# Splitting half of the down-projection weights with an accumulating DMA, and the buffering of the split weight tiles

A Trainium2 kernel in Tile, reviewed for correctness before it was run.

## The reference

~~~python
import jax, jax.numpy as jnp
from jax import lax
import numpy as np
D_MODEL = 2048
BATCH = 1
SEQ = 256
DEPTH = 1
HEAD_DIM = 128
N_HEADS_DIL = 8
N_HEADS_SB = 8
DIL_PATTERNS = ((128, 1), (512, 4), (2048, 16))
BLOCK = 128
ROT_DIM = HEAD_DIM // 4
ROPE_THETA = 500000.0
D_FF = 4 * D_MODEL
PLE_DIM = 256
EPS = 1e-6
W_DIL = N_HEADS_DIL * HEAD_DIM
W_SB = N_HEADS_SB * HEAD_DIM
D_IN = 3 * W_DIL + 3 * W_SB + 2 * D_MODEL
kernel_name = "hybrid_dilated_stickbreaking_gated_block"
def rmsnorm(x, g):
    xf = x.astype(jnp.float32)
    y = xf * lax.rsqrt(jnp.mean(xf * xf, axis=-1, keepdims=True) + EPS)
    return (y * g.astype(jnp.float32)).astype(x.dtype)
def partial_rope(x, pos):
    half = ROT_DIM // 2
    inv = ROPE_THETA ** (-jnp.arange(0, ROT_DIM, 2, dtype=jnp.float32) / ROT_DIM)
    ang = pos[:, None] * inv[None, :]
    cos = jnp.cos(ang)[None, :, None, :]
    sin = jnp.sin(ang)[None, :, None, :]
    xr = x[..., :ROT_DIM].astype(jnp.float32)
    x1, x2 = xr[..., :half], xr[..., half:]
    rot = jnp.concatenate([x1 * cos - x2 * sin, x2 * cos + x1 * sin], axis=-1)
    return jnp.concatenate([rot.astype(x.dtype), x[..., ROT_DIM:]], axis=-1)
def dilated_window(q, k, v, window, dilation):
    B, S, H, Dh = q.shape
    W = window // dilation
    assert W <= BLOCK
    M = S // dilation
    Mp = -(-M // BLOCK) * BLOCK
    nb = Mp // BLOCK
    def to_blocks(t):
        t = t.astype(jnp.float32).reshape(B, M, dilation, H, Dh).transpose(0, 2, 3, 1, 4)
        t = jnp.pad(t, ((0, 0), (0, 0), (0, 0), (0, Mp - M), (0, 0)))
        return t.reshape(B, dilation, H, nb, BLOCK, Dh)
    qb, kb, vb = to_blocks(q), to_blocks(k), to_blocks(v)
    def with_prev(t):
        prev = jnp.pad(t, ((0, 0), (0, 0), (0, 0), (1, 0), (0, 0), (0, 0)))[:, :, :, :-1]
        return jnp.concatenate([prev, t], axis=-2)
    kw, vw = with_prev(kb), with_prev(vb)
    s = jnp.einsum('bdhnqe,bdhnke->bdhnqk', qb, kw) * (HEAD_DIM ** -0.5)
    n_i = jnp.arange(nb)[:, None, None]
    q_i = jnp.arange(BLOCK)[None, :, None]
    k_i = jnp.arange(2 * BLOCK)[None, None, :]
    dist = BLOCK + q_i - k_i
    valid = (dist >= 0) & (dist <= W) & ((n_i > 0) | (k_i >= BLOCK))
    s = jnp.where(valid, s, -jnp.inf)
    m = jnp.max(s, axis=-1, keepdims=True)
    e = jnp.exp(s - m)
    den = jnp.sum(e, axis=-1, keepdims=True)
    o = jnp.einsum('bdhnqk,bdhnke->bdhnqe', e, vw) / den
    lse = (m + jnp.log(den))[..., 0]
    o = o.reshape(B, dilation, H, Mp, Dh)[:, :, :, :M].transpose(0, 3, 1, 2, 4).reshape(B, S, H, Dh)
    lse = lse.reshape(B, dilation, H, Mp)[:, :, :, :M].transpose(0, 3, 1, 2).reshape(B, S, H)
    return o, lse
def dilated_mixture(q, k, v):
    outs, lses = [], []
    for window, dilation in DIL_PATTERNS:
        o, l = dilated_window(q, k, v, window, dilation)
        outs.append(o)
        lses.append(l)
    o = jnp.stack(outs, axis=0)
    w = jax.nn.softmax(jnp.stack(lses, axis=0), axis=0)
    return jnp.sum(w[..., None] * o, axis=0)
def stick_breaking(q, k, v):
    B, S, H, Dh = q.shape
    nq = S // BLOCK
    qf = q.astype(jnp.float32).transpose(0, 2, 1, 3)
    kf = k.astype(jnp.float32).transpose(0, 2, 1, 3)
    vf = v.astype(jnp.float32).transpose(0, 2, 1, 3)
    qblocks = qf.reshape(B, H, nq, BLOCK, Dh).transpose(2, 0, 1, 3, 4)
    key_pos = jnp.arange(S)
    def one_block(args):
        qb, n = args
        z = jnp.einsum('bhqe,bhke->bhqk', qb, kf) * (HEAD_DIM ** -0.5)
        q_pos = n * BLOCK + jnp.arange(BLOCK)
        causal = key_pos[None, :] < q_pos[:, None]
        log_1mb = jnp.where(causal, jax.nn.log_sigmoid(-z), 0.0)
        after = lax.cumsum(log_1mb, axis=3, reverse=True) - log_1mb
        a = jnp.where(causal, jnp.exp(jax.nn.log_sigmoid(z) + after), 0.0)
        return jnp.einsum('bhqk,bhke->bhqe', a, vf)
    o = lax.map(one_block, (qblocks, jnp.arange(nq)))
    return o.transpose(1, 0, 3, 2, 4).reshape(B, S, H, Dh)
def setup_inputs(seed: int = 0) -> dict:
    key = jax.random.key(seed)
    ks = jax.random.split(key, 16)
    def w(k, shape, fan_in):
        return jax.random.normal(k, shape, jnp.float32) * (fan_in ** -0.5)
    def gain(k, shape):
        return 1.0 + 0.05 * jax.random.normal(k, shape, jnp.float32)
    return {
        "x": jax.random.normal(ks[0], (BATCH, SEQ, D_MODEL), jnp.float32),
        "p": jax.random.normal(ks[1], (DEPTH, BATCH, SEQ, PLE_DIM), jnp.float32),
        "g_mix": gain(ks[2], (DEPTH, D_MODEL)),
        "w_in": w(ks[3], (DEPTH, D_MODEL, D_IN), D_MODEL),
        "qn_gain": gain(ks[4], (DEPTH, HEAD_DIM)),
        "kn_gain": gain(ks[5], (DEPTH, HEAD_DIM)),
        "w_branch_a": w(ks[6], (DEPTH, W_DIL, D_MODEL), W_DIL),
        "w_branch_b": w(ks[7], (DEPTH, W_SB, D_MODEL), W_SB),
        "w_out": w(ks[8], (DEPTH, D_MODEL, D_MODEL), D_MODEL),
        "g_mlp": gain(ks[9], (DEPTH, D_MODEL)),
        "w_up": w(ks[10], (DEPTH, D_MODEL, D_FF), D_MODEL),
        "w_down": w(ks[11], (DEPTH, D_FF, D_MODEL), D_FF),
        "g_ple": gain(ks[12], (DEPTH, D_MODEL)),
        "w_ple_gate": w(ks[13], (DEPTH, D_MODEL, D_MODEL), D_MODEL),
        "w_ple_proj": w(ks[14], (DEPTH, PLE_DIM, D_MODEL), PLE_DIM),
    }
def reference(x, p, g_mix, w_in, qn_gain, kn_gain, w_branch_a, w_branch_b, w_out,
              g_mlp, w_up, w_down, g_ple, w_ple_gate, w_ple_proj):
    B, S, _ = x.shape
    pos = jnp.arange(S, dtype=jnp.float32)
    splits = np.cumsum([W_DIL, W_DIL, W_DIL, W_SB, W_SB, W_SB, D_MODEL])
    for i in range(DEPTH):
        h = rmsnorm(x, g_mix[i])
        proj = h @ w_in[i]
        qa, ka, va, qb, kb, vb, ga, gb = jnp.split(proj, splits, axis=-1)
        qa = qa.reshape(B, S, N_HEADS_DIL, HEAD_DIM)
        ka = ka.reshape(B, S, N_HEADS_DIL, HEAD_DIM)
        va = va.reshape(B, S, N_HEADS_DIL, HEAD_DIM)
        qa = partial_rope(rmsnorm(qa, qn_gain[i]), pos)
        ka = partial_rope(rmsnorm(ka, kn_gain[i]), pos)
        ya = dilated_mixture(qa, ka, va).astype(x.dtype).reshape(B, S, W_DIL)
        qb = qb.reshape(B, S, N_HEADS_SB, HEAD_DIM)
        kb = kb.reshape(B, S, N_HEADS_SB, HEAD_DIM)
        vb = vb.reshape(B, S, N_HEADS_SB, HEAD_DIM)
        yb = stick_breaking(qb, kb, vb).astype(x.dtype).reshape(B, S, W_SB)
        merged = jax.nn.sigmoid(ga) * (ya @ w_branch_a[i]) + jax.nn.sigmoid(gb) * (yb @ w_branch_b[i])
        x = x + merged @ w_out[i]
        hm = rmsnorm(x, g_mlp[i])
        x = x + jnp.square(jax.nn.relu(hm @ w_up[i])) @ w_down[i]
        hp = rmsnorm(x, g_ple[i])
        x = x + (p[i] @ w_ple_proj[i]) * jax.nn.sigmoid(hp @ w_ple_gate[i])
    return x
_drawn_inputs = setup_inputs
def setup_inputs(seed=0):
    import zlib
    import numpy as np
    out = dict(_drawn_inputs(seed))
    spreads = {}
    factors = {'qn_gain': 8.0, 'kn_gain': 8.0, 'g_ple': 24.015}
    for name, (base, spread) in spreads.items():
        noise = np.random.default_rng([zlib.crc32(name.encode()), seed]).standard_normal(out[name].shape)
        drawn = base * np.exp(spread * noise) if base else spread * noise
        out[name] = __import__('jax').numpy.asarray(drawn.astype(out[name].dtype))
    for name, factor in factors.items():
        out[name] = (out[name] * factor).astype(out[name].dtype)
    return out
~~~

## The kernel before

This version passed the check below.

~~~python
import math
from contextlib import ExitStack
import numpy as np
import concourse.bass as bass
import concourse.tile as tile
from concourse import mybir
from concourse._compat import with_exitstack
F32 = mybir.dt.float32
F32R = mybir.dt.float32r
AF = mybir.ActivationFunctionType
ALU = mybir.AluOpType
AX = mybir.AxisListType
PSUM = bass.MemoryType.PSUM
P = 128
T = 256
D = 2048
DT = D // P
DFF = 8192
NH = 8
DH = 128
ROT = 32
HALF = ROT // 2
EPS = 1e-6
SCALE = DH ** -0.5
NEG = -1e30
PATTERNS = ((128, 1), (512, 4), (2048, 16))
C_ID, C_ONES, C_TRI, C_LOGC, C_SBM, C_COS, C_SIN = 0, 128, 256, 384, 768, 1152, 1184
C_END = 1216
WARM = 1
def shape_constants():
    c = np.zeros((P, C_END), np.float32)
    c[:, C_ID:C_ID + P] = np.eye(P)
    c[:, C_ONES:C_ONES + P] = 1.0
    i = np.arange(P)
    c[:, C_TRI:C_TRI + P] = i[:, None] >= i[None, :]
    t, s = np.arange(T)[:, None], np.arange(T)[None, :]
    count = np.zeros((T, T), np.int64)
    for window, dil in PATTERNS:
        count += (t >= s) & (t - s <= window) & ((t - s) % dil == 0)
    logc = np.where(count > 0, np.log(np.maximum(count, 1)), NEG)
    c[:, C_LOGC:C_LOGC + P] = logc[:P, :P]
    c[:, C_LOGC + P:C_LOGC + 3 * P] = logc[P:]
    later = np.where(s.T < t.T, 0.0, NEG)
    c[:, C_SBM:C_SBM + T] = later[:P]
    c[:, C_SBM + T:C_SBM + T + P] = later[P:, P:]
    inv = (500000.0 ** (-np.arange(0, ROT, 2) / ROT)).astype(np.float32)
    ang = (np.arange(T, dtype=np.float32)[:, None] * inv[None, :]).astype(np.float64)
    for tt in range(2):
        c[:, C_COS + tt * HALF:C_COS + (tt + 1) * HALF] = np.cos(ang[tt * P:(tt + 1) * P])
        c[:, C_SIN + tt * HALF:C_SIN + (tt + 1) * HALF] = np.sin(ang[tt * P:(tt + 1) * P])
    return c
@with_exitstack
def layer_kernel(ctx: ExitStack, tc: tile.TileContext, xt, pt, gains, qkg, cst,
                 wa, wb, wba, wbb, wo, wup, wdn, wpg, wpp, out):
    nc = tc.nc
    const = ctx.enter_context(tc.tile_pool(name="const", bufs=1))
    blk = ctx.enter_context(tc.tile_pool(name="blk", bufs=15))
    wts = ctx.enter_context(tc.tile_pool(name="wts", bufs=3))
    work = ctx.enter_context(tc.tile_pool(name="work", bufs=2))
    W1, W2 = 8, 7
    psum = ctx.enter_context(tc.tile_pool(name="psum", bufs=4, space=PSUM))
    def block(shape, dtype, name):
        return blk.tile(shape, dtype, tag="blk", name=name)
    def bank(tag):
        return psum.tile([P, 512], F32, tag=tag, name=f"ps_{tag}")
    def split(hi, lo, src, scale=None):
        if scale is None:
            nc.scalar.activation(hi, src, AF.Copy)
            nc.vector.tensor_tensor(lo, src, hi.bitcast(F32), op=ALU.subtract)
        else:
            nc.scalar.activation(hi, src, AF.Copy, scale=scale)
            nc.vector.scalar_tensor_tensor(lo, src, scale, hi.bitcast(F32),
                                           op0=ALU.mult, op1=ALU.subtract)
    def load(src, nk, cols):
        raw = wts.tile([P, nk, cols], F32, tag="raw", name="raw")
        nc.sync.dma_start(raw.rearrange("p k c -> p (k c)"), src)
        return raw
    def split_weights(raw, nk, cols, step=None):
        step = step or 1024 // cols
        parts = []
        for k0 in range(0, nk, step):
            n = min(step, nk - k0)
            wh = wts.tile([P, n, cols], F32R, tag="wh", name="wh")
            wl = wts.tile([P, n, cols], F32R, tag="wl", name="wl")
            split(wh, wl, raw[:, k0:k0 + n, :])
            parts += [(wh[:, i, :], wl[:, i, :]) for i in range(n)]
        return parts
    def weights(src, nk, cols):
        return split_weights(load(src, nk, cols), nk, cols)
    clock = [0.0]
    pending = []
    def later(us, fn, *args):
        pending.append((clock[0] + us, len(pending), fn, args))
    def advance(us):
        clock[0] += us
        while True:
            due = [e for e in pending if e[0] <= clock[0]]
            if not due:
                return
            e = min(due, key=lambda e: e[:2])
            pending.remove(e)
            e[2](*e[3])
    def flat(a):
        return a.rearrange("p a t -> p (a t)")
    def group_t(chunks, rhs, tag="mm"):
        ps = [bank(tag) for _ in range(2)]
        last, kt = len(rhs) - 1, 0
        for src in chunks:
            for wh, wl in src if isinstance(src, list) else weights(src, 8, 256):
                for j in range(2):
                    c = slice(j * P, (j + 1) * P)
                    nc.tensor.matmul(ps[j], wh[:, c], flat(rhs[kt]), start=kt == 0, stop=False)
                    nc.tensor.matmul(ps[j][:, :T], wl[:, c], rhs[kt][:, 0, :], start=False,
                                     stop=kt == last)
                kt += 1
                advance(0.65)
        return ps
    def group_m(chunks, lhs, load=lambda src: weights(src, 4, 512)):
        ps = [bank("mm") for _ in range(2)]
        last, kt = len(lhs) - 1, 0
        for src in chunks:
            for wh, wl in load(src):
                for tt in range(2):
                    t = slice(tt * P, (tt + 1) * P)
                    nc.tensor.matmul(ps[tt], lhs[kt][:, 0, t], wh, start=kt == 0, stop=False)
                    nc.tensor.matmul(ps[tt], lhs[kt][:, 0, t], wl, start=False, stop=False)
                    nc.tensor.matmul(ps[tt], lhs[kt][:, 1, t], wh, start=False, stop=kt == last)
                kt += 1
                advance(1.3)
        return ps
    def halves(ps):
        t = work.tile([P, T], F32, tag="w1", name="ev", bufs=W1)
        s = work.tile([P, T], F32, tag="w1", name="es", bufs=W1)
        nc.scalar.activation(t, ps[:, T:], AF.Copy)
        nc.vector.tensor_tensor(s, ps[:, :T], t, op=ALU.add)
        return s
    def rsqrt(y, v, n):
        s = work.tile([P, n], F32, tag=f"rs{n}", name="rs_s", bufs=1)
        nc.scalar.activation(s, v, AF.Sqrt)
        nc.vector.reciprocal(y, s)
        nc.vector.tensor_tensor(s, y, y, op=ALU.mult)
        nc.vector.tensor_tensor(s, s, v, op=ALU.mult)
        nc.vector.tensor_scalar(s, s, -0.5, 1.5, op0=ALU.mult, op1=ALU.add)
        nc.vector.tensor_tensor(y, y, s, op=ALU.mult)
    def norm_rows(sq, tag):
        ps = bank("at")
        nc.tensor.matmul(ps[:, :T], ones, sq, start=True, stop=True)
        v = work.tile([P, T], F32, tag="w1", name="nv", bufs=W1)
        nc.vector.tensor_scalar(v, ps[:, :T], 1.0 / D, EPS, op0=ALU.mult, op1=ALU.add)
        rb = work.tile([P, T], F32, tag="rb", name=tag, bufs=1)
        rsqrt(rb, v, T)
        return rb
    x = [block([P, 8, T], F32, f"x{i}") for i in range(2)]
    gn = const.tile([P, 3, DT], F32, name="gn")
    nc.scalar.dma_start(gn, gains)
    warm = work.tile([P, 512], F32, tag="w2", name="warm", bufs=W2)
    nc.vector.memset(warm, 0.0)
    for _ in range(WARM):
        nc.tensor.matmul(bank("at"), warm[:, :P], warm, start=True, stop=True)
    cs = const.tile([P, C_END], F32, name="cs")
    gq = const.tile([P, 2, DH], F32, name="gq")
    ident = cs[:, C_ID:C_ID + P]
    ones = cs[:, C_ONES:C_ONES + P]
    tri = cs[:, C_TRI:C_TRI + P]
    logc = cs[:, C_LOGC:C_LOGC + 3 * P]
    sbm = cs[:, C_SBM:C_SBM + 3 * P]
    def xs(k):
        return x[k // 8][:, k % 8, :]
    def new_acts(name, n=DT):
        tiles = [block([P, 4, 2, T], F32R, f"{name}{i}") for i in range(n // 4)]
        return [tiles[k // 4][:, k % 4, :, :] for k in range(n)]
    h = new_acts("h")
    def load_x(a, b):
        nc.sync.dma_start(x[a // 8][:, a % 8:(b - 1) % 8 + 1, :], xt[:, a:b, :])
    def first_weights(c):
        k = 4 * c
        if c == 0:
            raw = wts.tile([P, 4, 512], F32, tag="raw", name="raw")
            for a, b in ((0, 1), (1, 2), (2, 4)):
                load_x(a, b)
                nc.sync.dma_start(raw[:, a:b, :].rearrange("p k c -> p (k c)"),
                                  wa[0, 0, :, a * 512:b * 512])
        else:
            load_x(k, k + 4)
            raw = load(wa[0, c], 4, 512)
        for i in range(k, k + 4):
            split(h[i][:, 0, :], h[i][:, 1, :], xs(i), gn[:, 0, i:i + 1])
        if c == 3:
            nc.sync.dma_start(cs, cst)
            nc.sync.dma_start(gq, bass.AP(tensor=qkg.tensor, offset=qkg.offset,
                                          ap=[[0, P], [DH, 2], [1, DH]]))
        return split_weights(raw, 4, 512, 1 if c == 0 else 2)
    acc = work.tile([P, T], F32, tag="acc", name="acc", bufs=1)
    def squares(i):
        q = work.tile([P, 2, T], F32, tag="w2", name="q", bufs=W2)
        nc.scalar.activation(q, x[i // 4][:, (i % 4) * 2:(i % 4) * 2 + 2, :], AF.Square)
        if i == 0:
            nc.gpsimd.tensor_tensor(acc, q[:, 0, :], q[:, 1, :], op=ALU.add)
        else:
            for j in range(2):
                nc.gpsimd.tensor_tensor(acc, acc, q[:, j, :], op=ALU.add)
    def token_norm():
        ps = bank("at")
        for tt in range(2):
            nc.tensor.matmul(ps[:, tt:tt + 1], acc[:, tt * P:(tt + 1) * P], ones[:, 0:1],
                             start=True, stop=True)
        v = work.tile([P, 2], F32, tag="tv", name="tv", bufs=1)
        nc.vector.tensor_scalar(v, ps[:, :2], 1.0 / D, EPS, op0=ALU.mult, op1=ALU.add)
        r = const.tile([P, 2], F32, name="rt")
        rsqrt(r, v, 2)
        return r
    qT = block([P, NH, T], F32, "qT")
    kT = block([P, NH, T], F32, "kT")
    va = block([P, 2, NH * DH], F32, "va")
    def qk_norm(ps, tt, g, gain, dst):
        raw = work.tile([P, 4, DH], F32, tag="w2", name="qraw", bufs=W2)
        sq = work.tile([P, 4, DH], F32, tag="w2", name="qsq", bufs=W2)
        nc.scalar.activation(raw.rearrange("p h d -> p (h d)"), ps, AF.Copy, scale=rt[:, tt:tt + 1])
        nc.vector.tensor_tensor(sq, raw, raw, op=ALU.mult)
        v = work.tile([P, 4], F32, tag="qv", name="qv")
        r = work.tile([P, 4], F32, tag="qr", name="qr")
        nc.vector.tensor_reduce(v, sq, axis=AX.X, op=ALU.add)
        nc.vector.tensor_scalar(v, v, 1.0 / DH, EPS, op0=ALU.mult, op1=ALU.add)
        rsqrt(r, v, 4)
        qn = work.tile([P, 4, DH], F32, tag="w2", name="qn", bufs=W2)
        nc.vector.tensor_tensor(qn, raw, r[:, :, None].to_broadcast([P, 4, DH]), op=ALU.mult)
        nc.gpsimd.tensor_tensor(qn, qn, gain[:, None, :].to_broadcast([P, 4, DH]), op=ALU.mult)
        ro = work.tile([P, 4, 4, HALF], F32, tag="ro", name="ro", bufs=1)
        x1, x2 = qn[:, :, :HALF], qn[:, :, HALF:ROT]
        cos = cs[:, C_COS + tt * HALF:C_COS + (tt + 1) * HALF][:, None, :].to_broadcast([P, 4, HALF])
        sin = cs[:, C_SIN + tt * HALF:C_SIN + (tt + 1) * HALF][:, None, :].to_broadcast([P, 4, HALF])
        for n, (a, b) in enumerate(((x1, cos), (x2, sin), (x2, cos), (x1, sin))):
            nc.gpsimd.tensor_tensor(ro[:, n], a, b, op=ALU.mult)
        nc.gpsimd.tensor_tensor(x1, ro[:, 0], ro[:, 1], op=ALU.subtract)
        nc.gpsimd.tensor_tensor(x2, ro[:, 2], ro[:, 3], op=ALU.add)
        later(22, qk_transpose, qn, tt, g, dst)
    def qk_transpose(qn, tt, g, dst):
        tp = bank("at")
        for i in range(4):
            nc.tensor.transpose(tp[:, i * P:(i + 1) * P], qn[:, i, :], ident)
        nc.scalar.activation(dst[:, 4 * g:4 * g + 4, tt * P:(tt + 1) * P],
                             tp.rearrange("p (h t) -> p h t", h=4), AF.Copy)
    rt = None
    for n, (dst, gain) in enumerate(((qT, gq[:, 0, :]), (kT, gq[:, 1, :]))):
        for g in range(2):
            if rt is None:
                ps = group_m(range(4), h, first_weights)
                for i in range(8):
                    squares(i)
                rt = token_norm()
                rb = norm_rows(acc, "rb0")
            else:
                ps = group_m([wa[2 * n + g, c] for c in range(4)], h)
            for tt in range(2):
                qk_norm(ps[tt], tt, g, gain, dst)
    def values(dst, first):
        for g in range(2):
            ps = group_m([wa[first + g, c] for c in range(4)], h)
            for tt in range(2):
                nc.scalar.activation(dst[:, tt, g * 512:(g + 1) * 512], ps[tt], AF.Copy,
                                     scale=rt[:, tt:tt + 1])
    values(va, 4)
    def attend(y, hd, at, v):
        o = bank("at")
        c = slice(hd * DH, (hd + 1) * DH)
        nc.tensor.matmul(o[:, :T], v[:, 0, c], at[:, :T], start=True, stop=False)
        nc.tensor.matmul(o[:, P:T], v[:, 1, c], at[:, T:T + P], start=False, stop=True)
        split(y[hd][:, 0, :], y[hd][:, 1, :], o[:, :T])
    def dilated_head(hd):
        s = bank("at")
        nc.tensor.matmul(s[:, :P], qT[:, hd, :P], kT[:, hd, :P], start=True, stop=True)
        nc.tensor.matmul(s[:, P:3 * P], qT[:, hd, P:], kT[:, hd, :], start=True, stop=True)
        z = work.tile([P, 3 * P], F32, tag="w2", name="z", bufs=W2)
        nc.vector.scalar_tensor_tensor(z, s[:, :3 * P], SCALE, logc, op0=ALU.mult, op1=ALU.add)
        st = work.tile([P, 4], F32, tag="st", name="st")
        parts = (slice(0, P), slice(P, 3 * P))
        for i, c in enumerate(parts):
            nc.vector.tensor_reduce(st[:, i:i + 1], z[:, c], axis=AX.X, op=ALU.max, negate=True)
        e = work.tile([P, 3 * P], F32, tag="w2", name="e", bufs=W2)
        for i, c in enumerate(parts):
            nc.scalar.activation(e[:, c], z[:, c], AF.Exp, bias=st[:, i:i + 1],
                                 accum_out=st[:, 2 + i:3 + i])
        rd = work.tile([P, 2], F32, tag="rd", name="rd")
        nc.vector.reciprocal(rd, st[:, 2:4])
        for i, c in enumerate(parts):
            nc.vector.tensor_scalar(e[:, c], e[:, c], rd[:, i:i + 1], None, op0=ALU.mult)
        later(6, dilated_transpose, hd, e)
    def dilated_transpose(hd, e):
        tp = bank("at")
        for i in range(3):
            nc.tensor.transpose(tp[:, i * P:(i + 1) * P], e[:, i * P:(i + 1) * P], ident)
        at = work.tile([P, 3 * P], F32, tag="w2", name="aT", bufs=W2)
        nc.scalar.activation(at, tp[:, :3 * P], AF.Copy)
        later(3, attend, ya, hd, at, va)
    def sb_head(hd):
        s = bank("at")
        nc.tensor.matmul(s[:, :T], kS[:, hd, :P], qS[:, hd, :], start=True, stop=True)
        nc.tensor.matmul(s[:, T:T + P], kS[:, hd, P:], qS[:, hd, P:], start=True, stop=True)
        z = work.tile([P, 3 * P], F32, tag="w2", name="z", bufs=W2)
        nc.vector.scalar_tensor_tensor(z, s[:, :3 * P], SCALE, sbm, op0=ALU.mult, op1=ALU.add)
        a = work.tile([P, 3 * P], F32, tag="w2", name="a", bufs=W2)
        nc.scalar.activation(a, z, AF.Abs)
        nc.scalar.activation(a, a, AF.Exp, scale=-1.0)
        nc.scalar.activation(a, a, AF.Ln, bias=1.0)
        sp = work.tile([P, 3 * P], F32, tag="w2", name="sp", bufs=W2)
        nc.vector.scalar_tensor_tensor(sp, z, 0.0, a, op0=ALU.max, op1=ALU.add)
        if hd % 2 == 0:
            sb_pair[:] = [[z], [work.tile([P, 6 * P], F32R, tag=n, name=n, bufs=1)
                                for n in ("sph", "spl")]]
        else:
            sb_pair[0].append(z)
        i, (hi, lo) = hd % 2, sb_pair[1]
        for o, src in ((i * T, sp[:, :T]), (2 * T + i * P, sp[:, T:])):
            c = slice(o, o + src.shape[-1])
            split(hi[:, c], lo[:, c], src)
        if i:
            later(8, sb_weights, hd, *sb_pair)
    def sb_weights(hd, zs, parts):
        c, d = bank("at"), bank("at")
        c2 = c.rearrange("p (h t) -> p h t", h=2)
        for n, sp in enumerate(parts):
            nc.tensor.matmul(c, tri_r, sp[:, :2 * T], start=n == 0, stop=False)
            nc.tensor.matmul(c2[:, :, P:], ones_r, sp[:, 2 * T:], start=False, stop=n == 1)
            nc.tensor.matmul(d[:, :2 * P], tri_r, sp[:, 2 * T:], start=n == 0, stop=n == 1)
        for i, z in enumerate(zs):
            nc.vector.tensor_tensor(z[:, :T], z[:, :T], c2[:, i, :], op=ALU.subtract)
            nc.vector.tensor_tensor(z[:, T:], z[:, T:], d[:, i * P:(i + 1) * P], op=ALU.subtract)
            at = work.tile([P, 3 * P], F32, tag="w2", name="aS", bufs=W2)
            nc.scalar.activation(at, z, AF.Exp)
            later(8 + 3 * i, attend, yb, hd - 1 + i, at, vb)
    ya = new_acts("ya", NH)
    qS = block([P, NH, T], F32, "qS")
    kS = block([P, NH, T], F32, "kS")
    nc.scalar.preload_act_table_set("natural_log_exp_and_others")
    for n, dst in enumerate((qS, kS)):
        for g in range(4):
            later(2, dilated_head, 4 * n + g)
            ps = group_t([wb[4 * n + g, c] for c in range(2)], h)
            for j in range(2):
                nc.vector.tensor_tensor(dst[:, 2 * g + j, :], halves(ps[j]), rb, op=ALU.mult)
    vb = block([P, 2, NH * DH], F32, "vb")
    values(vb, 6)
    yb = new_acts("yb", NH)
    sb_pair = []
    tri_r = const.tile([P, P], F32R, name="tri_r")
    ones_r = const.tile([P, P], F32R, name="ones_r")
    nc.scalar.activation(tri_r, tri, AF.Copy)
    nc.scalar.activation(ones_r, ones, AF.Copy)
    ga = [block([P, 8, T], F32, f"ga{i}") for i in range(2)]
    def gs(k):
        return ga[k // 8][:, k % 8, :]
    for g in range(8):
        later(2, sb_head, g)
        ps = group_t([wb[8 + g, c] for c in range(2)], h)
        for j in range(2):
            nc.vector.tensor_tensor(gs(2 * g + j), halves(ps[j]), rb, op=ALU.mult)
    for g in range(8):
        ps = group_t([wba[g, 0]], ya)
        for j in range(2):
            k = 2 * g + j
            nc.scalar.activation(gs(k), gs(k), AF.Sigmoid)
            nc.vector.tensor_tensor(gs(k), gs(k), halves(ps[j]), op=ALU.mult)
    m = new_acts("m")
    for g in range(8):
        pg = group_t([wb[16 + g, c] for c in range(2)], h)
        sg = []
        for j in range(2):
            s = work.tile([P, T], F32, tag="w1", name="sg", bufs=W1)
            nc.vector.tensor_tensor(s, halves(pg[j]), rb, op=ALU.mult)
            nc.scalar.activation(s, s, AF.Sigmoid)
            sg.append(s)
        ps = group_t([wbb[g, 0]], yb)
        for j in range(2):
            k = 2 * g + j
            nc.vector.tensor_tensor(sg[j], sg[j], halves(ps[j]), op=ALU.mult)
            nc.vector.tensor_tensor(sg[j], sg[j], gs(k), op=ALU.add)
            split(m[k][:, 0, :], m[k][:, 1, :], sg[j])
    def residual(k, ps, h, gain, acc):
        t = work.tile([P, T], F32, tag="w1", name="ev", bufs=W1)
        nc.scalar.activation(t, ps[:, T:], AF.Copy)
        nc.vector.tensor_tensor(xs(k), xs(k), ps[:, :T], op=ALU.add)
        nc.vector.tensor_tensor(xs(k), xs(k), t, op=ALU.add)
        if h is None:
            return
        split(h[k][:, 0, :], h[k][:, 1, :], xs(k), gn[:, gain, k:k + 1])
        if k == 0:
            nc.gpsimd.tensor_tensor(acc, xs(k), xs(k), op=ALU.mult)
        else:
            s = work.tile([P, T], F32, tag="w1", name="xq", bufs=W1)
            nc.gpsimd.tensor_tensor(s, xs(k), xs(k), op=ALU.mult)
            nc.gpsimd.tensor_tensor(acc, acc, s, op=ALU.add)
    h2 = new_acts("h2_")
    acc = work.tile([P, T], F32, tag="acc", name="acc", bufs=1)
    for g in range(8):
        ps = group_t([wo[g, c] for c in range(2)], m)
        for j in range(2):
            residual(2 * g + j, ps[j], h2, 1, acc)
    rbs = []
    later(8, lambda: rbs.append(norm_rows(acc, "rb1")))
    em, eparts = [], []
    def es(k):
        return em[k // 8][:, k % 8, :]
    def embedding():
        em.extend(block([P, 8, T], F32, f"em{i}") for i in range(2))
        praw = work.tile([P, 2, T], F32, tag="w2", name="praw", bufs=W2)
        nc.sync.dma_start(praw, pt)
        pr = block([P, 2, 2, T], F32R, "pr")
        prs = [pr[:, k, :, :] for k in range(2)]
        for k in range(2):
            split(prs[k][:, 0, :], prs[k][:, 1, :], praw[:, k, :])
        for g in range(8):
            later(10.4 * g + 8, embedding_group, g, prs)
    def embedding_group(g, prs):
        if g % 4 == 0:
            eparts.extend(weights(wpp[g // 4], 8, 256))
        ps = group_t([eparts[2 * g:2 * g + 2]], prs, "at")
        for j in range(2):
            t = work.tile([P, T], F32, tag="w1", name="ev", bufs=W1)
            nc.scalar.activation(t, ps[j][:, T:], AF.Copy)
            nc.vector.tensor_tensor(es(2 * g + j), ps[j][:, :T], t, op=ALU.add)
    for q in range(4):
        u = new_acts(f"u{q}_")
        if q == 3:
            embedding()
        for g in range(8):
            ps = group_t([wup[8 * q + g, c] for c in range(2)], h2)
            for j in range(2):
                s = halves(ps[j])
                nc.vector.tensor_tensor(s, s, rbs[0], op=ALU.mult)
                r = work.tile([P, T], F32, tag="w1", name="r2", bufs=W1)
                nc.vector.scalar_tensor_tensor(r, s, 0.0, s, op0=ALU.max, op1=ALU.mult)
                split(u[2 * g + j][:, 0, :], u[2 * g + j][:, 1, :], r)
        if q == 3:
            h3 = new_acts("h3_")
            acc = work.tile([P, T], F32, tag="acc", name="acc", bufs=1)
        for g in range(8):
            ps = group_t([wdn[g, 2 * q + c] for c in range(2)], u)
            for j in range(2):
                residual(2 * g + j, ps[j], h3 if q == 3 else None, 2, acc)
    later(8, lambda: rbs.append(norm_rows(acc, "rb2")))
    def gate_out(k, s):
        g = work.tile([P, T], F32, tag="w1", name="g", bufs=W1)
        o = work.tile([P, T], F32, tag="w1", name="o", bufs=W1)
        nc.vector.tensor_tensor(g, s, rbs[1], op=ALU.mult)
        nc.scalar.activation(g, g, AF.Sigmoid)
        nc.vector.tensor_tensor(o, g, es(k), op=ALU.mult)
        nc.vector.tensor_tensor(o, o, xs(k), op=ALU.add)
        nc.sync.dma_start(out[k], o)
    for g in range(7):
        ps = group_t([wpg[g, c] for c in range(2)], h3)
        for j in range(2):
            gate_out(2 * g + j, halves(ps[j]))
    parts = [weights(wpg[7, c], 8, 256) for c in range(2)]
    for j in range(2):
        ps = bank("mm")[:, :T]
        c = slice(j * P, (j + 1) * P)
        for kt, (wh, wl) in enumerate(parts[0] + parts[1]):
            nc.tensor.matmul(ps, wh[:, c], h3[kt][:, 0, :], start=kt == 0, stop=False)
            nc.tensor.matmul(ps, wh[:, c], h3[kt][:, 1, :], start=False, stop=False)
            nc.tensor.matmul(ps, wl[:, c], h3[kt][:, 0, :], start=False, stop=kt == DT - 1)
        gate_out(14 + j, ps)
def tiles_t(w, nk=8):
    k, n = w.shape
    w = w.reshape(k // (P * nk), nk, P, n // 256, 256).transpose(3, 0, 2, 1, 4)
    return np.ascontiguousarray(w).reshape(n // 256, k // (P * nk), P, nk * 256)
def tiles_m(w):
    k, n = w.shape
    w = w.reshape(k // (P * 4), 4, P, n // 512, 512).transpose(3, 0, 2, 1, 4)
    return np.ascontiguousarray(w).reshape(n // 512, k // (P * 4), P, 4 * 512)
def columns(a):
    t, k = a.shape
    return np.ascontiguousarray(a.reshape(t, k // P, P).transpose(2, 1, 0))
def kernel(x, p, g_mix, w_in, qn_gain, kn_gain, w_branch_a, w_branch_b, w_out,
           g_mlp, w_up, w_down, g_ple, w_ple_gate, w_ple_proj):
    import concourse.bacc as bacc
    from concourse.bass_utils import run_bass_kernel_spmd as run
    w = np.asarray(w_in)[0]
    wd = NH * DH
    token_major = np.concatenate([w[:, :3 * wd], w[:, 5 * wd:6 * wd]], axis=1)
    feature_major = np.concatenate([w[:, 3 * wd:5 * wd], w[:, 6 * wd:]], axis=1)
    arrays = {
        "xt": columns(np.asarray(x)[0]),
        "pt": columns(np.asarray(p)[0, 0]),
        "gains": np.ascontiguousarray(np.stack(
            [np.asarray(g)[0].reshape(DT, P).T for g in (g_mix, g_mlp, g_ple)], axis=1)),
        "qkg": np.stack([np.asarray(qn_gain)[0], np.asarray(kn_gain)[0]]),
        "cst": shape_constants(),
        "wa": tiles_m(token_major),
        "wb": tiles_t(feature_major),
        "wba": tiles_t(np.asarray(w_branch_a)[0]),
        "wbb": tiles_t(np.asarray(w_branch_b)[0]),
        "wo": tiles_t(np.asarray(w_out)[0]),
        "wup": tiles_t(np.asarray(w_up)[0]),
        "wdn": tiles_t(np.asarray(w_down)[0]),
        "wpg": tiles_t(np.asarray(w_ple_gate)[0]),
        "wpp": tiles_t(np.asarray(w_ple_proj)[0], 2).reshape(2, 4, P, 512).transpose(0, 2, 1, 3)
        .reshape(2, P, 2048),
    }
    arrays = {f"in_{k}": np.ascontiguousarray(v) for k, v in arrays.items()}
    nc = bacc.Bacc("TRN2", target_bir_lowering=False, num_devices=1)
    args = [nc.dram_tensor(n, a.shape, mybir.dt.from_np(a.dtype), kind="ExternalInput").ap()
            for n, a in arrays.items()]
    out = nc.dram_tensor("out", (DT, P, T), F32, kind="ExternalOutput").ap()
    with tile.TileContext(nc) as tc:
        layer_kernel(tc, *args, out)
    r = run(nc, [arrays], core_ids=[0])
    got = np.asarray(r.results[0]["out"])
    return np.ascontiguousarray(got.transpose(2, 0, 1)).reshape(1, T, D)
~~~

## The change

Each weight is split into a rounded float32r high part and a float32r remainder, and the subtraction for the remainder costs Vector engine time. For the first of the two chunks in every down-projection group, ScalarE writes the negated rounded weight into `wl` and the rounded weight into `wh`. A GpSimd DMA then adds the raw weight into `wl`, so the remainder is formed without the Vector engine. The `wh` and `wl` tags get a fourth buffer so that the DMA's latency can overlap the matmuls.

~~~diff
--- before.py
+++ after.py
@@ -74,20 +74,27 @@
     def load(src, nk, cols):
         raw = wts.tile([P, nk, cols], F32, tag="raw", name="raw")
         nc.sync.dma_start(raw.rearrange("p k c -> p (k c)"), src)
         return raw
-    def split_weights(raw, nk, cols, step=None):
+    def split_weights(raw, nk, cols, step=None, by_dma=False):
         step = step or 1024 // cols
         parts = []
         for k0 in range(0, nk, step):
             n = min(step, nk - k0)
-            wh = wts.tile([P, n, cols], F32R, tag="wh", name="wh")
-            wl = wts.tile([P, n, cols], F32R, tag="wl", name="wl")
-            split(wh, wl, raw[:, k0:k0 + n, :])
+            wh = wts.tile([P, n, cols], F32R, tag="wh", name="wh", bufs=4)
+            wl = wts.tile([P, n, cols], F32R, tag="wl", name="wl", bufs=4)
+            if by_dma:
+                src = raw[:, k0:k0 + n, :]
+                nc.scalar.activation(wl, src, AF.Copy, scale=-1.0)
+                nc.scalar.activation(wh, src, AF.Copy)
+                nc.gpsimd.dma_start(wl.rearrange("p k c -> p (k c)"),
+                                    src.rearrange("p k c -> p (k c)"), accum_op=ALU.add)
+            else:
+                split(wh, wl, raw[:, k0:k0 + n, :])
             parts += [(wh[:, i, :], wl[:, i, :]) for i in range(n)]
         return parts
-    def weights(src, nk, cols):
-        return split_weights(load(src, nk, cols), nk, cols)
+    def weights(src, nk, cols, by_dma=False):
+        return split_weights(load(src, nk, cols), nk, cols, by_dma=by_dma)
     clock = [0.0]
     pending = []
     def later(us, fn, *args):
         pending.append((clock[0] + us, len(pending), fn, args))
@@ -105,9 +112,10 @@
     def group_t(chunks, rhs, tag="mm"):
         ps = [bank(tag) for _ in range(2)]
         last, kt = len(rhs) - 1, 0
         for src in chunks:
-            for wh, wl in src if isinstance(src, list) else weights(src, 8, 256):
+            parts = src if isinstance(src, list) else src() if callable(src) else weights(src, 8, 256)
+            for wh, wl in parts:
                 for j in range(2):
                     c = slice(j * P, (j + 1) * P)
                     nc.tensor.matmul(ps[j], wh[:, c], flat(rhs[kt]), start=kt == 0, stop=False)
                     nc.tensor.matmul(ps[j][:, :T], wl[:, c], rhs[kt][:, 0, :], start=False,
@@ -433,9 +441,10 @@
         if q == 3:
             h3 = new_acts("h3_")
             acc = work.tile([P, T], F32, tag="acc", name="acc", bufs=1)
         for g in range(8):
-            ps = group_t([wdn[g, 2 * q + c] for c in range(2)], u)
+            ps = group_t([lambda c=c: weights(wdn[g, 2 * q + c], 8, 256, by_dma=c == 0)
+                          for c in range(2)], u)
             for j in range(2):
                 residual(2 * g + j, ps[j], h3 if q == 3 else None, 2, acc)
     later(8, lambda: rbs.append(norm_rows(acc, "rb2")))
     def gate_out(k, s):
~~~

## The check

The check is the build for the chip, then a run in the instruction-level simulator with its race detector on. The run must end, and the outputs must be finite and agree with the reference within bounds. The ways it can end:

A. it passes
B. a data race: two accesses to the same memory (SBUF, PSUM or DRAM) that nothing orders, a PSUM bank conflict among them
C. a semaphore race: a wait that different increments can meet, or an increment or clear that is not ordered with a wait and can change what the wait sees
D. deadlock or hang: instructions wait on each other for ever, whether the build finds the cycle, the simulator stops, or the run times out
E. NaN or inf turns up in an output or on the way
F. wrong values: finite, but they differ from the reference by more than the check allows
G. a read of memory that was never written or still holds another tile's data, or an access out of bounds
H. the build refuses the kernel: no space, an operand or instruction that the hardware rules do not allow, or a check of the builder such as low-precision accumulation
I. the chip stops the program with an error

## The review, before the run

**SBUF space (bytes per partition).** The change raises `wh` and `wl` from three slots to four and lowers nothing else. All four SBUF pools are entered through `ctx` and stay open to the end, so their sizes add up.

- `blk`: 15 slots. The largest tiles, `[P, 8, T]` F32 and `[P, 4, 2, T]` F32R, take 8192, which gives 122880.
- `const`: `gn` 192, `cs` 4864, `gq` 1024, `rt` 32 after padding, `tri_r` 512 and `ones_r` 512, which gives 7136.
- `work`, large tags: `w1` 8 × 1024, `w2` 7 × 2048, `rs256`, `rb`, `acc` and `ro` 1024 each, `sph` and `spl` 3072 each, which gives 32768.
- `work`, small tags: `rs2`, `rs4`, `tv`, `qv`, `qr`, `st` and `rd` take about 352. The pool total is about 33120.
- `wts` before: `raw` 3 × 8192, `wh` 3 × 4096, `wl` 3 × 4096, which gives 49152.
- `wts` after: 24576 + 16384 + 16384 = 57344.

The total before is about 212288. The Trainium skill's SBUF page gives 224 KiB active less 16 KiB of DMA-descriptor scratch, about 208 KiB or 212992 bytes usable. The old kernel therefore fits with about 700 bytes left.

The total after is about 220480, roughly 7.3 KiB over. A tag is sized to its largest tile, so the smaller `[P, 1, 512]` tiles of the first chunk save nothing. No pool is closed early. The small margin before also fits pools (`bufs=15`, `W1, W2 = 8, 7`) chosen to fill the space. The scratch cannot be assumed free, because the new DMA is issued from GpSimd, whose descriptor rings live there.

**The accumulating DMA.** `nc.gpsimd.dma_start(wl..., src..., accum_op=ALU.add)` reads F32 and writes F32R. The skill's DMA page counts a float32r destination as a cast. It allows both cast and accumulate only on the GpSimd path, which is the path used. Whether the builder accepts the two together is not shown, so a smaller chance of refusal remains here. Both sides flatten to 128 rows of 1024 contiguous elements, and the shapes agree.

**Ordering on `wl`.** ScalarE writes it, the DMA reads and writes it, and the matmuls read it. All three go through the same tile, so Tile orders the DMA after `nc.scalar.activation(wl, src, AF.Copy, scale=-1.0)` and the matmuls after the DMA's completion. There are no hand-written semaphores. Destination rows do not overlap, and each accumulate touches its own tile.

**Ordering on `raw`.** The sync DMA fills it, then the activations and the accumulates read it. The slot's release depends on all of its readers.

**Slots and deadlock.** A down-projection chunk makes two `wh` and two `wl` tiles and both are consumed before the group ends. The embedding holds two pairs for four groups. With three slots one pair still circulated, so four can only loosen this. The embedding groups are due at most 80.8 after the call, within the 83.2 of the `q == 3` up phase.

**Python.** `callable(src)` is true only for the lambdas in the down loop. Other callers pass lists or access patterns. `c=c` binds the chunk, and `g` and `q` are read inside the same `group_t` call.

**PSUM.** Tags `mm` and `at` have four banks each, eight in all, and the change adds none. Start and stop flags are unchanged.

**Numerics.** The rounding of `-w` mirrors that of `w`, so `wl` becomes `w - round(w)`, the same remainder as `split` gives. No uninitialised read: `wl` is fully written before the accumulate.

**Least trust:** `bufs=4` on `wh` and `wl`, which asks for 8 KiB where about 0.7 KiB is free. The accumulate into F32R comes second.

Chances: A 16%, B 2%, C 1%, D 2%, E 1%, F 2%, G 1%, H 74%, I 1%.

Forecast: H.

## The result

The version was refused by the build.

~~~text
ValueError: Not enough space for pool "work" with 32.34375 kb per partition, max_allocated=0 in MemoryType.SB. There was 24.875 kb per partition left
  Pool allocated at kernel.py:59
  line 514, in kernel: layer_kernel(tc, *args, out)
~~~

## The repair

A later version passed the same check. Against the failing version:

~~~diff
--- before.py
+++ after.py
@@ -54,7 +54,7 @@
                  wa, wb, wba, wbb, wo, wup, wdn, wpg, wpp, out):
     nc = tc.nc
     const = ctx.enter_context(tc.tile_pool(name="const", bufs=1))
-    blk = ctx.enter_context(tc.tile_pool(name="blk", bufs=15))
+    blk = ctx.enter_context(tc.tile_pool(name="blk", bufs=14))
     wts = ctx.enter_context(tc.tile_pool(name="wts", bufs=3))
     work = ctx.enter_context(tc.tile_pool(name="work", bufs=2))
     W1, W2 = 8, 7
~~~

## Why

**The fault.** Two lines ask for more SBUF than is left:

`wh = wts.tile([P, n, cols], F32R, tag="wh", name="wh", bufs=4)`
`wl = wts.tile([P, n, cols], F32R, tag="wl", name="wl", bufs=4)`

The pool is opened with `bufs=3`, so each tag gains one slot. A slot has the size of the tag's largest tile. `step = step or 1024 // cols` makes that 1024 float32r elements, or 4096 bytes per partition. The two extra slots cost 8192 bytes.

**The arithmetic.** The SBUF pools are entered in the order `const`, `blk`, `wts`, `work`, and all stay open to the end. In bytes per partition:

- `const`: 7136.
- `blk`: 15 × 8192 = 122880.
- `wts`: 3 × 8192 for `raw`, plus 4 × 4096 for `wh` and 4 × 4096 for `wl`, which is 57344. It was 49152 before.
- `work`: 33120, which is exactly the message's 32.34375 kb.

The message gives 24.875 kb left, or 25472 bytes. The shortfall is 33120 − 25472 = 7648 bytes. With the old `wts`, 25472 + 8192 = 33664 bytes would have been left, so `work` fitted with 544 to spare. A change that adds 8192 bytes against 544 free must be refused.

The message names `work` although the change does not touch it. `work` is the last SBUF pool entered, so it meets the shortage. Counted from the repair's hunk header, the reported line 59 is the line that opens `work`.

**The repair.** It has one effective line: `blk` goes from `bufs=15` to `bufs=14`. That returns one 8192-byte slot, exactly what the two new slots cost. The same 544 bytes remain, and the version passes. This cures the shortage, because the total really falls to the old figure.

The price is one activation slot. In code order, the stick-breaking phase has 15 `blk` tiles alive when the second `yb` tile is first written. They are `x` (2), `h` (4), `ya` (2), `qS`, `kS`, `vb`, `yb` (2) and `ga` (2). `attend` for head 4 falls due in the trip `g = 6`, and `sb_head` for head 7 still needs `qS` and `kS` in the trip `g = 7`. With 14 slots some first write must wait, or other work must move ahead of it. The passing run shows that this is resolved without deadlock. It does not show how, or what time it costs.

**What has nothing to do with it.** The `by_dma` branch, the accumulating `nc.gpsimd.dma_start`, the `callable(src)` test and the lambdas are all unchanged in the version that passed. Adding a float32 source into a float32r destination from GpSimd is therefore accepted and gives values within bounds in that run.

**Not settled.** The counted pools plus the 25472 bytes left make 212832 bytes, 160 short of 208 KiB. The source of that difference is not shown, nor is the meaning of `max_allocated=0`. Dropping `bufs=4` from both tiles would also restore the old total (not run).

## On a chip

No program reaches the chip, because the build refuses the kernel. The limit still rests on the chip's memory, as its active size less a reserved part: the Trainium skill's SBUF page gives 224 KiB active per partition on trn2, less a 16 KiB DMA-descriptor scratch. The counted pools come to about 220480 bytes, so fitting them would mean taking scratch bytes, which serve descriptors of GpSimd-issued DMAs like the new one; that consequence was not run.

## The review in hindsight

The review was right, both in the letter and in the place. The step that decided it was adding up every SBUF pool before looking at the new DMA, noting that "All four SBUF pools are entered through `ctx` and stay open to the end, so their sizes add up." Its figure for `work`, "The pool total is about 33120", equals the message's 32.34375 kb exactly. It also saw that the smaller tiles of the first chunk save nothing, since a tag is sized to its largest tile.

Its margin was slightly off. It put the free space at "about 700 bytes" and the excess at "roughly 7.3 KiB". The message implies 544 bytes and 7.47 KiB. The 160 bytes come from taking 208 KiB as exact, and they do not change the verdict.

Its second suspicion, the accumulate into float32r, was left open rather than asserted. The repaired version keeps that DMA and passes.

## What to carry to other kernels

When a change raises `bufs` on a tag, multiply the extra slots by the tag's largest tile and set the result against the bytes still free, summing every pool open at the same time. The pool named in the message is the one that found no room, which need not be the one that grew. When space is won back by taking a slot from another pool, count the tiles of that pool alive at once, because the saving may be paid for in waiting.
